# A change to a kernel

A Trainium2 kernel in raw Bass. Each change is traced through the code before it is run; then its result is given, and at the end why.

## The inputs

From the reference program:

~~~python
D_MODEL = 1024
BATCH = 1
SEQ = 512
DEPTH = 2
DEC_BATCH = 8
DEC_SEQ = 8
PAST_LEN = 256
PAGE_SIZE = 128
SSD_HEADS = 6
SSD_HEAD_DIM = 64
SSD_INNER = SSD_HEADS * SSD_HEAD_DIM
SSD_GROUPS = 2
SSD_STATE = 128
SSD_CONV = 4
SSD_CONV_DIM = SSD_INNER + 2 * SSD_GROUPS * SSD_STATE
SSD_CHUNK = 64
GLA_HEADS = 4
GLA_HEAD_K = 32
GLA_HEAD_V = 64
GLA_DK = GLA_HEADS * GLA_HEAD_K
GLA_DV = GLA_HEADS * GLA_HEAD_V
GLA_GATE_RANK = 16
GLA_TAU = 16.0
GLA_CHUNK = 16
ATT_HEADS = 6
ATT_HEAD_DIM = 64
ATT_DIM = ATT_HEADS * ATT_HEAD_DIM
DILATION_PATTERNS = ((128, 1), (512, 4), (2048, 16))
ATT_MAX_WINDOW = 2048
ATT_KEYS = DILATION_PATTERNS[0][0] // DILATION_PATTERNS[0][1] + 1
ATT_Q_BLOCK = 64
D_MIX = SSD_INNER + GLA_DV + ATT_DIM
IN_SPLITS = (SSD_INNER, SSD_CONV_DIM, SSD_HEADS,
             GLA_DK, GLA_DK, GLA_DV, GLA_DV, GLA_GATE_RANK,
             ATT_DIM, ATT_DIM, ATT_DIM)
D_IN_PROJ = sum(IN_SPLITS)
D_FF = ((8 * D_MODEL // 3 + 127) // 128) * 128
~~~

The reference program's inputs, by name, type and shape:

~~~text
x_prompt: float32 [1, 512, 1024]
x_sample: float32 [8, 8, 1024]
c_prompt: float32 [1, 1024]
c_sample: float32 [8, 1024]
state_ssd: float32 [2, 8, 6, 64, 128]
state_ssd_conv: float32 [2, 8, 3, 896]
state_gla: float32 [2, 8, 4, 32, 64]
cache_attn_k: float32 [2, 8, 256, 6, 64]
cache_attn_v: float32 [2, 8, 256, 6, 64]
w_in: float32 [2, 1024, 3222]
w_out: float32 [2, 1024, 1024]
ssd_conv_w: float32 [2, 4, 896]
ssd_conv_b: float32 [2, 896]
ssd_dt_bias: float32 [2, 6]
ssd_a_log: float32 [2, 6]
ssd_d: float32 [2, 6]
ssd_norm_w: float32 [2, 384]
gla_w_gate: float32 [2, 16, 128]
gla_b_gate: float32 [2, 128]
gla_norm_w: float32 [2, 64]
norm_w: float32 [2, 3, 1024]
w_mod: float32 [2, 1024, 9216]
b_mod: float32 [2, 9216]
ffn1_w_in: float32 [2, 1024, 5632]
ffn1_w_out: float32 [2, 2816, 1024]
ffn2_w_in: float32 [2, 1024, 5632]
ffn2_w_out: float32 [2, 2816, 1024]
norm_f: float32 [1024]
~~~

## The kernel

This version passes the check below. Parts that the changes do not touch are left out, as marked.

~~~python
import math
from contextlib import ExitStack
import concourse.bass as bass
from concourse import mybir
F32 = mybir.dt.float32
F32R = mybir.dt.float32r
I32 = mybir.dt.int32
ALU = mybir.AluOpType
ACT = mybir.ActivationFunctionType
AX = mybir.AxisListType
D = 1024
DEPTH = 2
SEQ = 512
NB, NI = 8, 8
TS = NB * NI
T = SEQ + TS
HALF = T // 2
P = 128
# ... lines 19 to 28 left out
GH, GK, GV = 4, 32, 64
GDV = GH * GV
# ... lines 31 to 35 left out
NCH = SEQ // P
NTT = NCH + 1
# ... lines 38 to 48 left out
IN_UNITS = [("gqk", O_GQ, 256), ("lr", O_LR, 128), ("gv", O_GV, 256),
# ... lines 50 to 52 left out
DT_AT = 32
# ... lines 54 to 88 left out
def program(nc, A, O):
    ctx = ExitStack()
    with ctx:
# ... lines 92 to 98 left out
        def sem(name):
            if name not in stage_sems:
                stage_sems[name] = stage_ctx.enter_context(nc.semaphore(name))
            return stage_sems[name]
# ... lines 103 to 130 left out
        PS = ctx.enter_context(nc.psum_tensor("PS", [P, 8, 512], F32))
        MASKS = (("levm", 8 * P), ("nwin", SEQ), ("ndec", PAST + TS), ("rmask", T), ("hmask", GDV), ("bd64", P), ("gts", P),
# ... lines 133 to 140 left out
        nwin, ndec, rmask, hmask, bd64, gts, tri = [mask(n) for n, _ in MASKS[1:]]
# ... lines 142 to 146 left out
        def carve(tensor, sizes, start=0):
            out, at = [], start
            for shape in sizes:
                v = tensor[:, at:at + size(shape)]
                if len(shape) == 2:
                    v = v.rearrange("p (a b) -> p a b", a=shape[0])
                elif len(shape) == 3:
                    v = v.rearrange("p (a b c) -> p a b c", a=shape[0], b=shape[1])
                out.append(v)
                at += size(shape)
            return out
# ... lines 158 to 163 left out
        def place(name, at, shape, dt=F32):
# ... lines 165 to 185 left out
        def bc(ap, axis, n):
            v = ap.unsqueeze(axis)
            shape = list(v.shape)
            shape[axis] = n
            return v.to_broadcast(shape)
# ... lines 191 to 217 left out
        def load_unit(e, n, i=0):
# ... lines 219 to 233 left out
            elif kind[0] == "in" and IN_UNITS[kind[1]][0] == "lr":
                for a, b, c0 in ((0, DT_AT, O_LR), (DT_AT, w, O_DT)):
                    e.dma_start(dst[:, :, a:b], dram_rows(A["w_in"], l)[:, :, c0:c0 + b - a]).then_inc(w_ready[n % 2], 16)
# ... lines 237 to 252 left out
        def split_hi(e, wH, n, i=0):
# ... lines 254 to 256 left out
            e.activation(slot_view(wH, n), slot_view(wslot, n), ACT.Copy).then_inc(w_hi, 1)
# ... lines 258 to 272 left out
        def out_hi(e, n):
# ... lines 274 to 276 left out
            e.activation(w[:], wslot[:, n % 2, :], ACT.Copy).then_inc(w_hi, 1)
# ... lines 278 to 331 left out
        def sum_squares(e, h, bank):
            e.matmul(PS[:, bank, 0:HALF], ones[:], half(rms, h), start=True, stop=False, skip_group_check=True)
            return e.matmul(PS[:, bank, 0:HALF], ones[:], half(sq[:, 1, :], h), start=False, stop=True,
                            skip_group_check=True)
# ... lines 336 to 339 left out
        def next_hi(e, unit):
            n, high, _ = unit
            e.wait_ge(w_ready[n % 2], 32 * (n // 2 + 1))
            e.activation(high, wslot[:, n % 2, 0:high.shape[-1]], ACT.Copy).then_inc(w_hi, 1)
# ... lines 344 to 351 left out
        with ExitStack() as st:
# ... lines 353 to 369 left out
            def _(e):
                for t in range(NCH):
                    e.dma_start(xin[:, t, :], A["x_prompt"][0, t * P:(t + 1) * P, :]).then_inc(s_in, 16)
                e.dma_start(xin[0:TS, NCH, :], A["x_sample"].rearrange("b i d -> (b i) d")).then_inc(s_in, 16)
# ... lines 374 to 412 left out
            def _(e):
                e.dma_start(cin[0:1, :], A["c_prompt"]).then_inc(s_cin, 16)
                e.dma_start(cin[1:NSEQ, :], A["c_sample"]).then_inc(s_cin, 16)
                e.dma_start(nfr[0:DT, :], A["norm_f"].rearrange("(a p) -> a p", p=P)).then_inc(s_cin, 16)
# ... lines 417 to 430 left out
                for d in range(DT):
                    e.wait_ge(s_tp, d + 1)
                    e.activation(xT[:, d, 0:SEQ], PS[:, 2 * (d % 2), :], ACT.Copy).then_inc(s_xp, 1)
                    e.activation(xT[:, d, SEQ:T], PS[:, 2 * (d % 2) + 1, 0:TS], ACT.Copy).then_inc(s_xs, 1)
# ... lines 435 to 446 left out
                for h in range(2):
                    e.activation(half(xsq[:, 0, :], h), PS[:, 2 + h, 0:HALF], ACT.Copy).then_inc(sem("part_sums_kept"), 1)
# ... lines 449 to 662 left out
        def tail_dve(e, q, m, banks, first_done, second_done, opening, before=lambda: None):
# ... lines 664 to 695 left out
        def ffn_block(l, q, k, m_gate, n0, next_units, pending):
# ... lines 697 to 699 left out
            if True:
# ... lines 701 to 766 left out
                def down_hi(e, n, i=0):
# ... lines 768 to 773 left out
                    e.activation(down_w(wqH, n), w_raw(n)[:, 0:HF * P], ACT.Copy).then_inc(w_hi, 1)
# ... lines 775 to 778 left out
                with nc.Block(no_gpsimd_drain=True) as block:
# ... lines 780 to 967 left out
                    def _(e):
                        def hi_gate(n, i, free):
                            raw_ready(e, n, i)
                            free()
                            e.activation(wqH[:, 0:2 * QW], w_raw(n)[:, 0:2 * QW], ACT.Copy).then_inc(hi, 1)
# ... lines 973 to 976 left out
                        def hi_sums():
                            e.activation(wqH[:, 2 * QW:4 * QW], sums, ACT.Copy).then_inc(hi, 1)
# ... lines 979 to 982 left out
                        def copy(g, m, dst, bank, done):
# ... lines 984 to 986 left out
                            e.activation(dst, PS[:, bank, 0:HALF], ACT.Copy).then_inc(snap, 1)
# ... lines 988 to 1037 left out
                        e.activation(wqH[:, 5 * QW:7 * QW], w_raw(n0 + 2)[:, 2 * QW:4 * QW], ACT.Copy).then_inc(w_hi, 1)
# ... lines 1039 to 1047 left out
                        def high_t(m):
                            e.wait_ge(sem(q + "t_ops"), (2, 3, 1, 4)[m])
                            e.activation(x_type(xH, XT2 + m), tb[:, m, :], ACT.Copy).then_inc(sem(q + "t_high"), 1)
# ... lines 1051 to 1351 left out
        for l in range(DEPTH):
# ... lines 1353 to 1357 left out
            (mix,) = carve(mix_t, [(DT, T)])
# ... lines 1359 to 1362 left out
            U_SIZES = [(CT, T + CONV - 1), (CT, NB, NI + CONV - 1), (CT, NTAIL)]
            U_t = own(ssd_in, "ssd_in", [P, sum(size(x) for x in U_SIZES)])
            U, Us, tail = carve(U_t, U_SIZES)
            xc = U[:, :, 0:T]
            (tiny,) = carve(small, [(14, 32)], 64)
# ... lines 1368 to 1376 left out
            glr, gv = scoped(gla_in2, "gla_in", [(1, T), (NTT, GDV)])
            gqT, gkT, glr = gqk[:, 0, :], gqk[:, 1, :], glr[:, 0, :]
            oT = gqk
# ... lines 1380 to 1392 left out
            Sn, Pr, PT = carve(att_t, [(2, SEQ), (2, SEQ), (2, NCH, P)])
            tmp_t = own(scope, q + "tmp", [P, 2 * T])
            (tmp,), ts = carve(tmp_t, [(2, T)]), Sn[:, 0, :]
# ... lines 1396 to 1408 left out
            def unit(u):
                return 2 * (u // (2 * NCH)) + u % 2, u // 2 % NCH
# ... lines 1411 to 1421 stand in the diff
            G, ga, gb, eG, qE, kE, wg = [v[:, 0, :] for v in (G, eG, kE, eG, qE, kE, wg)]
            LEVELS = [None, 0, 1, 6, 5, 4, 3, 2]
# ... lines 1424 to 1434 left out
            group_of = {k: min(n for n, g in enumerate(groups) if g[1] == k) for k in ("gqk", "lr", "gv", "aqk", "gr")}
            GATE_AT = group_of["gv"]
# ... lines 1437 to 1439 left out
            ATT_FROM = last_group[max(u for u, x in enumerate(IN_UNITS) if x[0] in ("aqk", "av"))] + 1
            CONV_ORDER = [g[4] - NJ for g in groups if g[1] == "zx" and g[4] >= NJ]
            CIN_AT = 6
            CIN_TURN = 3
            def conv_of(s):
# ... lines 1445 to 1451 stand in the diff
                n, part = divmod(s - DENSE_LAG, 2)
                return (ATT_FROM + n, part) if n >= 0 and ATT_FROM + n < NG else (None, 0)
            with nc.Block(no_gpsimd_drain=True) as block:
                @block.sync
                def _(e):
                    for dst, name in ((bias6, "ssd_dt_bias"), (alog6, "ssd_a_log"), (d6, "ssd_d")):
# ... lines 1458 to 1479 stand in the diff
                                for m in range(ATT_FROM - 2 * NTT + t, ATT_FROM, NTT):
                                    e.wait_ge(kept_by[m], kept_no[m])
                                if t < NCH:
                                    dst = O["v_p"][bass.ds(l, 1), 0, t * P:(t + 1) * P].rearrange("a t h d -> (a t) (h d)")
                                else:
                                    dst = O["v_s"][bass.ds(l, 1)].rearrange("a b i h d -> (a b i) (h d)")
                                e.dma_start(dst, av[0:P if t < NCH else TS, t, :]).then_inc(sem("v_stored"), 16)
                        load_unit(e, n)
                    e.wait_ge(sem("gla_stored"), 16 * 2 * GH)
                    e.wait_ge(sem("v_stored"), 16 * NTT)
# ... lines 1490 to 1496 stand in the diff
                    e.memset(dt_x, 0.0).then_inc(sem("dt_zero"), 1)
                    e.wait_ge(sem("gla_stored"), 16 * 2 * GH)
                    e.memset(U[:, :, 0:CONV - 1], 0.0).then_inc(sem("u_pads"), 1)
                @block.tensor
                def _(e):
                    def group(n, part=0, parts=1):
                        u, kind, form, c, m = groups[n]
                        b = bank_of(n)
                        if part == 0 and (n == 0 or groups[n - 1][0] != u):
                            e.wait_ge(w_split, u_in + u + 1)
                        if part == 0 and n >= 2:
                            e.wait_ge(kept_by[n - 2], kept_no[n - 2])
                        width = IN_UNITS[u][2]
                        w = [slot_view(x, u_in + u).rearrange("p (k n) -> p k n", k=DT) for x in (wH, wL)]
                        for kt in range(part * DT // parts, (part + 1) * DT // parts):
                            if form == "feature":
                                ins = products(e, [PS[:, b + h, 0:HALF] for h in range(2)],
                                               [x[:, kt, c * P:(c + 1) * P] for x in w],
                                               x_parts(hH, hL, kt), kt == 0, kt == DT - 1)
                            else:
                                at = kt * T + c * P
                                ins = products(e, [PS[:, b, 0:width]], [h[:, at:at + P] for h in (hH, hL)],
                                               [[x[:, kt, :] for x in w]], kt == 0, kt == DT - 1)
                        if part == parts - 1:
                            ins.then_inc(group_done, 1)
                    def gate_in():
# ... lines 1523 to 1529 left out
                        for c in range(NTT):
                            nt = P if c < NCH else TS
                            ins = e.matmul(PS[0:nt, 6, c * SH:(c + 1) * SH], glr[DT_AT:DT_AT + SH, c * P:c * P + nt],
                                           ident[DT_AT:DT_AT + SH, DT_AT:DT_AT + SH], start=True, stop=True,
                                           tile_position=(DT_AT, 0))
                        ins.then_inc(sem("dt_turned"), 1)
                    def level(n):
                        k_ = gkT if n == 0 else kx[:, n % 2, :]
                        q_ = gqT if n <= 1 else qx[:, n % 2, :]
# ... lines 1539 to 1544 left out
                        else:
                            e.wait_ge(sem("lev_qk"), LEV_QK[n])
                            e.wait_ge(sem("lev_kept"), GH * n)
                        for c in range(NCH):
                            for h in range(GH):
                                r = slice(h * GK, (h + 1) * GK)
                                ins = e.matmul(PS[:, 4 + h, c * HC:(c + 1) * HC], k_[r, c * P:(c + 1) * P],
                                               lev_columns(n, q_[r, c * P:(c + 1) * P]), start=True, stop=True,
                                               tile_position=(h * GK, 0))
                        if lev_width(n) == T:
                            for h in range(GH):
                                r = slice(h * GK, (h + 1) * GK)
                                ins = e.matmul(PS[0:TS, 4 + h, NCH * HC:NCH * HC + TS // 2], k_[r, SEQ:T],
                                               lev_columns(n, q_[r, SEQ:T]), start=True, stop=True,
                                               tile_position=(h * GK, 0))
                        ins.then_inc(sem("lev_scored"), 1)
                    def turn_ke():
                        e.wait_ge(sem("lev_kept"), GH * NLEV)
                        e.wait_ge(sem("kE_ready"), 2)
                        for c in range(NCH):
                            e.transpose(PS[:, 4, c * P:(c + 1) * P], kE[:, c * P:(c + 1) * P], ident[:])
                        e.transpose(PS[0:TS, 5, 0:P], kE[:, SEQ:T], ident[:]).then_inc(sem("kE_turned"), 1)
                    def intra(out, rows, tt, w, h):
                        return e.matmul(out, gv[rows, tt, h * GV:(h + 1) * GV], w, start=False, stop=True,
                                        skip_group_check=True)
# ... lines 1570 to 1598 stand in the diff
                                        Ws[0:TS, h, :], h)
                        ins.then_inc(sem("gla_o"), 1)
                    def gla_norm_sums():
                        for p2 in range(2):
                            e.wait_ge(sem("o_squares"), p2 + 1)
                            e.wait_ge(sem("masks_loaded"), 16)
                            for h in range(2):
                                ins = e.matmul(PS[:, 4 + 2 * p2 + h, 0:HALF], bd64[:], halves(oroot[p2])[:, h, :],
                                               start=True, stop=True)
                            ins.then_inc(sem("o_sumsq"), 1)
                    def turn_cin():
                        e.wait_ge(sem("cin_loaded"), 16)
                        e.wait_ge(sem("gla_new"), 2)
                        for c in range(CT):
                            ins = e.transpose(PS[:, 7, c * NC3:(c + 1) * NC3], cin_rows[0:NC3, c * P:(c + 1) * P],
                                              ident[0:NC3, 0:NC3])
                        ins.then_inc(sem("cin_turned"), 1)
# ... lines 1616 to 1627 stand in the diff
                        if u >= 2:
                            e.wait_ge(sem("neg_scores"), u if u % 2 == 0 else u - 1)
# ... lines 1630 to 1671 left out
                    third_group(0)
                    first_groups(1)
# ... lines 1674 to 1684 stand in the diff
                        if 0 <= n - LEV_AT < NLEV:
                            level(n - LEV_AT)
# ... lines 1687 to 1689 left out
                            gla_chunk(n - STATE_AT - 1)
                        if n == STATE_AT + 1 + NCH:
# ... lines 1692 to 1697 stand in the diff
                            group(n, part, 2)
# ... lines 1699 to 1705 stand in the diff
                        if 0 <= s - 4 < NU and s % 2 == 0:
                            values(s - 4)
# ... lines 1708 to 1711 left out
                def keep(e, n, on_scalar):
# ... lines 1713 to 1715 left out
                    def move(dst, src, f=None, scale=1.0):
                        if on_scalar:
                            return e.activation(dst, src, ACT.Copy if f is None else f, scale=scale)
# ... lines 1719 to 1724 left out
                    elif kind == "gqk":
                        if m == 0:
                            ins = move(halves(gqT), bank2(b), scale=GK ** -0.5)
                        else:
                            ins = move(halves(gkT), bank2(b))
                    elif kind == "lr":
                        move(halves(glr[0:RANK, :]), PS[0:RANK, b:b + 2, 0:HALF])
                        ins = move(halves(glr[DT_AT:DT_AT + SH, :]), PS[DT_AT:DT_AT + SH, b:b + 2, 0:HALF])
                    elif kind == "gr":
                        ins = move(halves(grT[:, m, :]), bank2(b), ACT.Silu)
                    elif kind in ("av", "gv"):
                        width = IN_UNITS[u][2]
                        dst = av[0:nt, c, m * width:(m + 1) * width] if kind == "av" else gv[0:nt, c, :]
                        ins = move(dst, PS[0:nt, b, 0:width])
                    elif m < 3:
                        ins = move(halves(zT[:, m, :]), bank2(b), ACT.Silu)
                    else:
                        t = m - 3
                        e.wait_ge(sem("gla_stored"), 16 * 2 * GH)
                        move(U[:, t, CONV - 1:CONV - 1 + HALF], PS[:, b, 0:HALF])
                        move(U[:, t, CONV - 1 + HALF:CONV - 1 + SEQ], PS[:, b + 1, 0:SEQ - HALF])
                        ins = move(Us[:, t, :, CONV - 1:],
                                   PS[:, b + 1, SEQ - HALF:HALF].rearrange("p (b i) -> p b i", i=NI))
                    ins.then_inc(kept_by[n], 1)
                @block.scalar
                def _(e):
# ... lines 1751 to 1759 left out
                    e.activation(samples_of_h(hH), ts.rearrange("p (d t) -> p d t", d=DT), ACT.Copy)\
# ... lines 1761 to 1770 left out
                    def o_copy(u):
                        h, i = unit(u)
                        r = slice((h % 2) * AD, (h % 2 + 1) * AD)
                        e.wait_ge(sem("o_done"), u + 1)
                        e.activation(aqT[r, h // 2, i * P:(i + 1) * P], PS[r, 7, 0:P], ACT.Copy)\
                            .then_inc(sem("o_kept"), 1)
                    def lev_exp(n):
# ... lines 1778 to 1790 stand in the diff
                            e.wait_ge(sem("dt_kept"), 4)
                            e.activation(dt_abs, dt_abs, ACT.Exp, scale=-1.0).then_inc(sem("dt_exp"), 1)
# ... lines 1793 to 1798 left out
                        if n == GATE_AT + 2:
                            e.wait_ge(sem("g_sum"), 1)
                            e.activation(eG, G, ACT.Exp).then_inc(sem("eG_ready"), 1)
                            e.wait_ge(sem("g_end"), 2)
                            e.activation(kE, gb, ACT.Exp, scale=-1.0).then_inc(sem("kE_exp"), 1)
# ... lines 1804 to 1808 left out
                        if n == STATE_AT:
                            e.wait_ge(sem("kE_turned"), 1)
                            e.activation(kEt[:, 0:NCH, :], PS[:, 4, :].rearrange("p (c k) -> p c k", k=P), ACT.Copy)\
                                .then_inc(sem("kEt_kept"), 1)
                            e.activation(kEt[0:TS, NCH, :], PS[0:TS, 5, 0:P], ACT.Copy).then_inc(sem("kEt_kept"), 1)
                        if n == STATE_AT + 1 + NCH:
                            e.wait_ge(sem("gla_o"), NCH + 1)
                            e.activation(oT[:, :, 0:SEQ], PS[:, 4:6, :], ACT.Copy).then_inc(sem("oT_kept"), 1)
                            e.activation(oT[:, :, SEQ:T], PS[:, 6, 0:2 * TS].rearrange("p (a t) -> p a t", a=2), ACT.Copy)\
                                .then_inc(sem("oT_kept"), 1)
                            e.wait_ge(sem("oT_kept"), 2)
                            for p2 in range(2):
                                e.activation(oroot[p2], oT[:, p2, :], ACT.Square).then_inc(sem("o_squares"), 1)
                        if n == STATE_AT + 2 + NCH:
                            for p2 in range(2):
# ... lines 1824 to 1829 stand in the diff
                        n = group_of_tile[t]
                        e.wait_ge(kept_by[n], kept_no[n])
# ... lines 1832 to 1839 left out
                        e.activation(cv[:, i % 2, SEQ:T].rearrange("p (b i) -> p b i", i=NI), Us[:, t, :, 0:NI],
                                     ACT.Identity, scale=w0, bias=cb).then_inc(sem("conv_first"), 1)
                    for s in range(NS):
                        if 1 <= s <= NU:
# ... lines 1844 to 1850 stand in the diff
                            e.wait_ge(sem("conv_done"), CONV_ORDER.index(t) + 1)
                            e.activation(xc[:, t, :], xc[:, t, :], ACT.Silu)
# ... lines 1853 to 1856 left out
                def _(e):
                    link = Link(e, q + "norm_step")
                    s3 = ts.rearrange("p (d t) -> p d t", d=DT)
                    s4 = ts.rearrange("p (d b i) -> p d b i", d=DT, i=NI)
# ... lines 1861 to 1915 left out
                    def gates():
                        e.wait_ge(sem("gate_in"), 1)
                        e.tensor_scalar(halves(G), bank2(4), cols[:, R_BGATE:R_BGATE + 1], None, ALU.add)\
                            .then_inc(sem("gate_biased"), 1)
                        e.wait_ge(sem("gate_biased"), 1)
                        absolute(e, ga, G).then_inc(sem("gate_abs"), 1)
# ... lines 1922 to 1954 left out
                    def gla_norm(p2, h):
                        r, o = oroot[p2][:, h * HALF:(h + 1) * HALF], oT[:, p2, h * HALF:(h + 1) * HALF]
                        e.wait_ge(sem("o_root"), p2 + 1)
                        gla(e.reciprocal(r, r))
                        e.tensor_tensor(o, o, r, ALU.mult).then_inc(sem("o_scaled"), 1)
                    def taps(i):
# ... lines 1961 to 1966 left out
                        for k in range(1, CONV):
# ... lines 1968 to 1974 left out
                            ins = e.scalar_tensor_tensor(out=out, in0=Us[:, t, :, k:k + NI], scalar=w, in1=cs,
# ... lines 1976 to 1979 left out
                    def gate_sums():
# ... lines 1981 to 1983 left out
                        e.tensor_tensor_scan(G, rmask[:], gb, 0.0, ALU.mult, ALU.add).then_inc(sem("g_sum"), 1)
                        e.wait_ge(sem("g_sum"), 1)
                        for a, z, w in ((0, SEQ, P), (SEQ, T, NI)):
                            g3 = G[:, a:z].rearrange("p (c t) -> p c t", t=w)
# ... lines 1988 to 1990 left out
                    def distances(n):
                        k, w = LEVELS[n], lev_width(n)
                        x, g = X[:, n % 2, 0:w], G[:, 0:w]
# ... lines 1994 to 2004 left out
                    def scaled(n):
                        k, w = LEVELS[n], lev_width(n)
                        x, k_, q_ = X[:, n % 2, 0:w], kx[:, n % 2, 0:w], qx[:, n % 2, 0:w]
# ... lines 2008 to 2020 left out
                    def lev_keep(n, h):
# ... lines 2022 to 2027 left out
                        w4 = part(W[:, h, :].rearrange("p (c t) -> p c t", t=P))
                        p4 = scores_of(PS[:, 4 + h, 0:NCH * HC], NCH)
                        m4 = part(bc(levm[:, m, :], 1, NCH))
                        if lev_width(n) == T:
                            ws = part(bc(Ws[0:TS, h, :], 1, 1))
                            ps = scores_of(PS[0:TS, 4 + h, NCH * HC:NCH * HC + TS // 2], 1)
                            ms = part(bc(levm[0:TS, m, 0:TS], 1, 1))
# ... lines 2035 to 2037 left out
                        else:
                            e.wait_ge(sem("lev_kept"), GH * (n - 1) + h + 1)
                            if lev_width(n) == T:
                                e.copy_predicated(ws, ms.bitcast(I32), ps)
                            ins = e.copy_predicated(w4, m4.bitcast(I32), p4)
                        ins.then_inc(sem("lev_kept"), 1)
# ... lines 2044 to 2072 stand in the diff
                        if n == GATE_AT + 1:
                            gate_sums()
                        if n == GATE_AT + 2:
# ... lines 2076 to 2079 left out
                        if 0 <= v < NLEV:
# ... lines 2081 to 2085 left out
                            for h in range(GH):
                                lev_keep(v, h)
                            if v == 0:
                                e.wait_ge(sem("kE_exp"), 1)
                                e.tensor_tensor(kE, kE, gkT, ALU.mult).then_inc(sem("kE_ready"), 1)
                                e.wait_ge(sem("eG_ready"), 1)
                                e.tensor_tensor(qE, eG, gqT, ALU.mult).then_inc(sem("kE_ready"), 1)
                        if n == STATE_AT:
# ... lines 2094 to 2108 stand in the diff
                        n, part = group_at(s)
                        if s < NU and s % 2 == 0:
                            negate(s)
# ... lines 2112 to 2114 left out
                        if s == CIN_TURN:
                            e.wait_ge(sem("gla_stored"), 16 * 2 * GH)
                            e.wait_ge(sem("cin_turned"), 1)
# ... lines 2118 to 2125 stand in the diff
                            taps(conv_of(s))
            scope.close()
            gla_in2.close()
# ... lines 2129 to 2159 left out
            def tok(c):
                return (slice(c * P, (c + 1) * P), P) if c < NCH else (slice(SEQ, T), TS)
            with nc.Block(no_gpsimd_drain=True) as block:
                @block.sync
                def _(e):
                    def cache(name, b):
                        return A[name][bass.ds(l, 1), b].rearrange("a (s p) h d -> p (a s) (h d)", p=P)
# ... lines 2167 to 2169 left out
                    for t in range(NTT):
                        e.wait_ge(sem("ktok_kept"), t + 1)
                        if t < NCH:
                            dst = O["k_p"][bass.ds(l, 1), 0, t * P:(t + 1) * P].rearrange("a t h d -> (a t) (h d)")
                        else:
                            dst = O["k_s"][bass.ds(l, 1)].rearrange("a b i h d -> (a b i) (h d)")
                        e.dma_start(dst, key_rows(t)[0:P if t < NCH else TS]).then_inc(sem("k_stored"), 16)
                    e.wait_ge(sem("rows_kept"), 2)
                    e.dma_start(O["conv_p"][bass.ds(l, 1), 0].rearrange("a r n -> (a r) n"),
                                rows[0:CONV - 1, :]).then_inc(sem("rows_stored"), 16)
                    e.dma_start(O["conv_s"][bass.ds(l, 1)].rearrange("a b r n -> (a b r) n"),
# ... lines 2181 to 2185 left out
                    for b in range(NB):
                        e.dma_start(h0n[:, b], A["state_ssd"][bass.ds(l, 1), b]
# ... lines 2188 to 2208 left out
                def _(e):
# ... lines 2210 to 2240 left out
                    def outputs(p):
# ... lines 2242 to 2253 left out
                        for h in range(SH):
                            j, h2 = divmod(h, 2)
# ... lines 2256 to 2279 left out
                    def old_state_out(p, b):
                        e.wait_ge(sem("h0T_kept"), b + 1)
                        for h in range(SH):
                            j, h2 = divmod(h, 2)
                            at = j * TS + b * NI
                            ins = e.matmul(PS[h2 * 64:(h2 + 1) * 64, 6, at:at + NI], h0T[:, b % 2, h * SP_:(h + 1) * SP_],
                                           EC[:, p % 2, h, b * NI:(b + 1) * NI], start=False, stop=(b == NB - 1),
                                           skip_group_check=True)
                        ins.then_inc(sem("y_done") if b == NB - 1 else sem("h0_used"), 1)
                    def new_states(half):
# ... lines 2290 to 2296 left out
                        for h in range(SH):
                            j, h2 = divmod(h, 2)
                            g = h // R3
                            ins = e.matmul(PS[h2 * 64:(h2 + 1) * 64, NEW_BANKS[j], :], xdEs[r, h * SP_:(h + 1) * SP_],
                                           Btm[r, :, g * SN:(g + 1) * SN], start=True, stop=True,
                                           tile_position=(r.start, h2 * 64))
# ... lines 2303 to 2436 left out
                def _(e):
# ... lines 2438 to 2453 left out
                    def keep_keys(b):
# ... lines 2455 to 2460 left out
                        e.activation(KT[:, b % 2, 2, :], PS[:, 3, 0:PAST], ACT.Copy).then_inc(sem("ky_kept"), 1)
                    def keep_h0(b):
# ... lines 2463 to 2465 left out
                        e.activation(h0T[:, b % 2, :], PS[:, 2 + b % 2, 0:SI], ACT.Copy).then_inc(sem("h0T_kept"), 1)
# ... lines 2467 to 2476 left out
                    for k in range(NKB + 2):
                        p, g = divmod(k, 2)
                        exps(k)
                        if k == 0:
                            e.wait_ge(sem("rows_turned"), 1)
                            e.activation(rows[0:NTAIL, 0:512], PS[0:NTAIL, 2, :], ACT.Copy).then_inc(sem("rows_kept"), 1)
# ... lines 2483 to 2517 left out
                    for kt in READY[:2]:
                        e.activation(mix_tile(0, kt), mix[:, kt, :], ACT.Copy).then_inc(sem("mix_hi"), 1)
                    e.wait_ge(sem("dec_o_turned"), 1)
                    for h2 in range(2):
                        r = slice(h2 * AD, (h2 + 1) * AD)
                        e.activation(aqT[r, :, SEQ:T].rearrange("p j (b i) -> p j b i", i=NI),
                                     PS[r, 1, 0:SI].rearrange("p (j b i) -> p j b i", j=NJ, i=16)
                                     [:, :, :, h2 * NI:(h2 + 1) * NI], ACT.Copy).then_inc(sem("dec_o_kept"), 1)
                    e.wait_ge(sem("dec_o_kept"), 2)
                    for kt in READY[2:]:
                        e.activation(mix_tile(0, kt), mix[:, kt, :], ACT.Copy).then_inc(sem("mix_hi"), 1)
# ... lines 2529 to 2535 left out
                def _(e):
# ... lines 2537 to 2539 left out
                    def steps(p):
# ... lines 2541 to 2544 left out
                        e.tensor_tensor(Gm[:, p % 2, :].rearrange("p (h t) -> p h t", t=P)[0:n, :, 0:n],
                                        bc(tri[:] if c < NCH else tri8[:], 1, SH),
                                        bc(a_[0:n, c * SH:(c + 1) * SH], 2, n), ALU.mult).then_inc(sem("gm_ready"), 1)
                    def times_dt(p):
# ... lines 2549 to 2553 left out
                        e.tensor_tensor(heads(xdt[0:n, p % 2, :]), heads(PS[0:n, 7, 0:SI]),
                                        bc(dt_[0:n, c * SH:(c + 1) * SH], 2, SP_), ALU.mult).then_inc(sem("xdt_ready"), 1)
# ... lines 2556 to 2642 left out
                    e.tensor_copy(aexp[0:TS], bc(a_[0:TS, NCH * SH:NTT * SH], 2, SP_)).then_inc(sem("aexp_ready"), 1)
# ... lines 2644 to 2712 left out
            with nc.Block(no_gpsimd_drain=True) as block:
# ... lines 2714 to 2766 left out
                def _(e):
# ... lines 2768 to 2771 left out
                    for kt in ORDER[len(READY):]:
                        e.wait_ge(sem("y_normed"), 4)
                        e.activation(mix_tile(0, kt), mix[:, kt, :], ACT.Copy).then_inc(sem("mix_rest_hi"), 1)
# ... lines 2775 to 2817 left out
        with ExitStack() as st:
            hf, yt = scoped(st, "final", [(DT, T), (NTT, D)])
            with nc.Block() as block:
# ... lines 2821 to 2864 left out
                def _(e):
                    clear_retired(e)
                    for t in range(NTT):
                        e.wait_ge(sem("y_kept0"), t + 1)
                        e.wait_ge(sem("y_kept1"), t + 1)
                        if t < NCH:
                            e.dma_start(O["y_p"][0, t * P:(t + 1) * P, :], yt[:, t, :]).then_inc(sem("y_stored"), 16)
# ... lines 2872 to 2891 left out
    arrays, ins, outs = {}, {}, {}
# ... lines 2893 to 2895 left out
        ins[name] = nc.dram_tensor(f"in_{name}", a.shape, _mybir.dt.from_np(a.dtype), kind="ExternalInput").ap()
# ... lines 2897 to 2901 left out
~~~

## The check

Each version is built for the chip and then run in the instruction-level simulator with its race detector on. The run must end, and the outputs must be finite and agree with the reference within bounds. A version can fail by a data race, a semaphore race, a deadlock, NaN or inf, wrong values, a read of memory that it has not written, or a refusal by the build. The simulator fills memory that was never written with NaN and refuses most reads of bytes that still belong to an earlier tile. The race detector takes semaphore waits and drains, with what follows from them, as order. Queue order serves between TensorE's matmuls and transposes, except in the row-tile case below; on another engine it does not order a compute instruction's write after an earlier compute instruction's read, whatever the distance. It also counts as data races, when nothing orders them, two engines on one PSUM bank and 32-partition quadrant, reads included; two matmuls from different row tiles of one tiling mode into one bank and quadrant; and two Pool instructions in which different Q7 cores both read or both write the same 16 partitions, the cores being counted from each operand's start partition. A wait on an engine's compute instruction covers its earlier compute instructions. Most reads of SBUF or PSUM bytes last written under another tensor's name are refused, padding included.

## Change 1, to the kernel above

~~~diff
--- before.py
+++ after.py
@@ -1411,11 +1411,10 @@
             scale = AD ** -0.5
             nmax, rsum = small[:, 0:NU], small[:, NU:2 * NU]
             W, kEt, wg = carve(mix_t, [(GH, SEQ), (NTT, P), (1, P)])
-            G, eG, kE, S0, St, Ws = carve(U_t, [(1, T), (1, T), (1, T), (NB, GDV), (2, GDV), (GH, TS)])
+            G, eG, kE, S0, St, Ws = carve(U_t, [(1, T), (1, T), (1, T), (NB, GV), (2, GV), (GH, TS)])
             X, qx, qE = carve(att_t, [(2, T), (2, T), (1, T)])
             kx = tmp
             (kEm,) = carve(att_t, [(NB, P)])
-            masked = qx[:, 0, 0:GDV]
             cv = tmp
             oroot = [rms[:], tmp[:, 0, :]]
             cin_rows = gv.rearrange("p c v -> p (c v)")[:, 0:CT * P]
@@ -1445,7 +1444,7 @@
                 i, odd = divmod(s - CIN_AT - 2, 2)
                 return i if not odd and 0 <= i < CT else None
             SILU_AT = {19: CONV_ORDER[:3], 21: CONV_ORDER[3:6], 23: CONV_ORDER[6:]}
-            GLA_NORM_AT = {1: ((0, 0), (0, 1)), 4: ((1, 0),), 6: ((1, 1),)}
+            GLA_NORM_AT = {2: ((0, 1),), 4: ((1, 0),), 6: ((1, 1),)}
             DENSE_LAG = 2
             NS = NU + 3
             def group_at(s):
@@ -1458,22 +1457,21 @@
                         e.dma_start(dst, A[name][bass.ds(l, 1)].to_broadcast([P, SH])).then_inc(sem("ssd_params"), 16)
                     e.dma_start(wg[0:RANK, :], A["gla_w_gate"][l]).then_inc(sem("wg_loaded"), 16)
                     e.dma_start(masks[:], mask_rows).then_inc(sem("masks_loaded"), 16)
-                    e.wait_ge(sem("gla_zero"), 2)
                     for h in range(GH):
-                        e.dma_start(S0[h * GK:(h + 1) * GK, :, h * GV:(h + 1) * GV],
-                                    A["state_gla"][l, :, h].rearrange("b k v -> k b v")).then_inc(sem("s0_loaded"), 16)
+                        e.dma_start(S0[h * GK:(h + 1) * GK], A["state_gla"][l, :, h].rearrange("b k v -> k b v"))\
+                            .then_inc(sem("s0_loaded"), 16)
                     for n in range(u_in + 2, u_out + 2):
                         if n == u_in + 4:
                             clear_retired(e)
                         if n == u_in + 11:
-                            e.wait_ge(sem("gla_state"), 2 * NCH)
+                            e.wait_ge(sem("gla_state"), NCH)
                             for h in range(GH):
-                                e.dma_start(O["gla_p"][l, 0, h], St[h * GK:(h + 1) * GK, NCH % 2, h * GV:(h + 1) * GV])\
+                                e.dma_start(O["gla_p"][l, 0, h], St[h * GK:(h + 1) * GK, NCH % 2, :])\
                                     .then_inc(sem("gla_stored"), 16)
                             e.wait_ge(sem("gla_new"), 2)
                             for h in range(GH):
                                 e.dma_start(O["gla_s"][l, :, h].rearrange("b k v -> k b v"),
-                                            S0[h * GK:(h + 1) * GK, :, h * GV:(h + 1) * GV]).then_inc(sem("gla_stored"), 16)
+                                            S0[h * GK:(h + 1) * GK]).then_inc(sem("gla_stored"), 16)
                             e.dma_start(cin_rows[0:NC3, :], A["state_ssd_conv"][bass.ds(l, 1)]
                                         .rearrange("a b r n -> (a b r) n")).then_inc(sem("cin_loaded"), 16)
                             for t in range(NTT):
@@ -1490,7 +1488,6 @@
                     e.wait_ge(sem("masks_loaded"), 16)
                 @block.gpsimd
                 def _(e):
-                    e.memset(S0[:], 0.0).then_inc(sem("gla_zero"), 1)
                     e.memset(St[:, 0, :], 0.0).then_inc(sem("gla_zero"), 1)
                     for h in (hH, hL):
                         e.memset(h[:, DT * T:].bitcast(F32), 0.0).then_inc(sem("pads_ready"), 1)
@@ -1570,29 +1567,38 @@
                     def gla_chunk(c):
                         if c == 0:
                             e.wait_ge(sem("kEt_kept"), 2)
-                            e.wait_ge(sem("gla_zero"), 2)
+                            e.wait_ge(sem("gla_zero"), 1)
                         if c >= 2:
-                            e.wait_ge(sem("gla_masked"), c - 1)
-                        e.matmul(PS[:, 6 + c % 2, 0:GDV], kEt[:, c, :], gv[:, c, :], start=True, stop=True)\
-                            .then_inc(sem("gla_local"), 1)
+                            e.wait_ge(sem("gla_state"), c - 1)
+                        for h in range(GH):
+                            ins = e.matmul(PS[h * GK:(h + 1) * GK, 6 + c % 2, 0:GV], kEt[:, c, h * GK:(h + 1) * GK],
+                                           gv[:, c, h * GV:(h + 1) * GV], start=True, stop=True, tile_position=(0, h * GK))
+                        ins.then_inc(sem("gla_local"), 1)
                         if c >= 1:
-                            e.wait_ge(sem("gla_state"), 2 * c)
-                        for p2 in range(2):
-                            e.matmul(PS[:, 4 + p2, c * P:(c + 1) * P], St[:, c % 2, p2 * P:(p2 + 1) * P],
-                                     qE[:, c * P:(c + 1) * P], start=True, stop=False, skip_group_check=True)
-                            for h2 in range(2):
-                                h = 2 * p2 + h2
-                                ins = intra(PS[h2 * GV:(h2 + 1) * GV, 4 + p2, c * P:(c + 1) * P], slice(0, P), c,
-                                            W[:, h, c * P:(c + 1) * P], h)
+                            e.wait_ge(sem("gla_state"), c)
+                        for h in range(GH):
+                            p2, h2 = divmod(h, 2)
+                            r = slice(h * GK, (h + 1) * GK)
+                            e.matmul(PS[h2 * GV:(h2 + 1) * GV, 4 + p2, c * P:(c + 1) * P], St[r, c % 2, :],
+                                     qE[r, c * P:(c + 1) * P], start=True, stop=False, skip_group_check=True,
+                                     tile_position=(h * GK, h2 * GV))
+                        for h in range(GH):
+                            p2, h2 = divmod(h, 2)
+                            ins = intra(PS[h2 * GV:(h2 + 1) * GV, 4 + p2, c * P:(c + 1) * P], slice(0, P), c,
+                                        W[:, h, c * P:(c + 1) * P], h)
                         ins.then_inc(sem("gla_o"), 1)
                     def gla_sample_out():
                         e.wait_ge(sem("s0_loaded"), 16 * GH)
-                        e.wait_ge(sem("gla_masked"), NCH)
-                        for p2 in range(2):
-                            for b in range(NB):
-                                e.matmul(PS[:, 6, p2 * TS + b * NI:p2 * TS + (b + 1) * NI], S0[:, b, p2 * P:(p2 + 1) * P],
-                                         qE[:, SEQ + b * NI:SEQ + (b + 1) * NI], start=(p2 == 0 and b == 0), stop=False,
-                                         skip_group_check=True)
+                        e.wait_ge(sem("gla_state"), NCH)
+                        for n in range(NB + 2):
+                            for h in range(GH):
+                                p2, h2 = divmod(h, 2)
+                                b = n - 2 * p2
+                                if 0 <= b < NB:
+                                    r = slice(h * GK, (h + 1) * GK)
+                                    e.matmul(PS[h2 * GV:(h2 + 1) * GV, 6, p2 * TS + b * NI:p2 * TS + (b + 1) * NI],
+                                             S0[r, b, :], qE[r, SEQ + b * NI:SEQ + (b + 1) * NI], start=(p2 == 0 and b == 0),
+                                             stop=False, skip_group_check=True, tile_position=(h * GK, h2 * GV))
                         for h in range(GH):
                             p2, h2 = divmod(h, 2)
                             ins = intra(PS[h2 * GV:(h2 + 1) * GV, 6, p2 * TS:(p2 + 1) * TS], slice(0, TS), NCH,
@@ -1616,12 +1622,13 @@
                     def gla_sample_state():
                         e.wait_ge(sem("kEm_ready"), 1)
                         e.wait_ge(sem("o_root"), 2)
-                        for n in range(NB // 2):
-                            for b in (n, n + NB // 2):
-                                r = slice(b // 4 * NB // 2 * NI, (b // 4 + 1) * NB // 2 * NI)
-                                ins = e.matmul(PS[:, 4 + b // 2, (b % 2) * GDV:(b % 2 + 1) * GDV], kEm[r, b, :],
-                                               gv[r, NCH, :], start=True, stop=True)
-                                ins.then_inc(sem("gla_new_local"), 1)
+                        for b in range(NB):
+                            r = slice(b // 4 * 32, (b // 4 + 1) * 32)
+                            for h in range(GH):
+                                ins = e.matmul(PS[h * GK:(h + 1) * GK, 7, b * GV:(b + 1) * GV], kEm[r, b, h * GK:(h + 1) * GK],
+                                               gv[r, NCH, h * GV:(h + 1) * GV], start=True, stop=True,
+                                               tile_position=(r.start, h * GK))
+                        ins.then_inc(sem("gla_new_local"), 1)
                     def scores(u):
                         h, i = unit(u)
                         r = slice((h % 2) * AD, (h % 2 + 1) * AD)
@@ -1674,11 +1681,7 @@
                     third_group(1).then_inc(group_done, 1)
                     e.wait_ge(sem("pads_ready"), 2)
                     for n in range(ATT_FROM):
-                        if n == ATT_FROM - 1:
-                            group(n, 0, 2)
-                            gla_sample_state()
-                            group(n, 1, 2)
-                        elif n >= 3:
+                        if n >= 3:
                             group(n)
                         if n == GATE_AT:
                             gate_in()
@@ -1692,6 +1695,8 @@
                             gla_sample_out()
                         if n == STATE_AT + 2 + NCH:
                             gla_norm_sums()
+                        if n == ATT_FROM - 1:
+                            gla_sample_state()
                     for s in range(NS):
                         n, part = group_at(s)
                         if n is not None:
@@ -1699,7 +1704,6 @@
                         if s == 0:
                             for m in range(ATT_FROM - 2, ATT_FROM):
                                 e.wait_ge(kept_by[m], kept_no[m])
-                            e.wait_ge(sem("gla_new"), 2)
                         if s < NU and s % 2 == 0:
                             scores(s)
                             scores(s + 1)
@@ -1778,13 +1782,14 @@
                         w = lev_width(n)
                         e.wait_ge(sem("lev_dist"), n)
                         e.activation(X[:, n % 2, 0:w], X[:, n % 2, 0:w], ACT.Exp).then_inc(sem("lev_exp"), 1)
-                    def after_group(n):
+                    def keep_group(n):
                         if on_act[n]:
                             keep(e, n, True)
+                    def split_ahead(n):
                         if n in last_group and groups[n][0] + 2 < NU_IN:
                             split_hi(e, wH, u_in + groups[n][0] + 2)
                     for n in range(ATT_FROM):
-                        after_group(n)
+                        keep_group(n)
                         if n == GATE_AT:
                             e.wait_ge(sem("gate_abs"), 1)
                             e.activation(ga, ga, ACT.Exp, scale=-1.0).then_inc(sem("gate_exp"), 1)
@@ -1824,6 +1829,7 @@
                                 e.wait_ge(sem("o_sumsq"), p2 + 1)
                                 e.activation(halves(oroot[p2]), bank2(4 + 2 * p2), ACT.Sqrt, scale=1.0 / GV, bias=epsc[:])\
                                     .then_inc(sem("o_root"), 1)
+                        split_ahead(n)
                     def first_tap(i):
                         t = CONV_ORDER[i]
                         w0, cb = convw[:, t:t + 1], cols[:, R_CONVB + t:R_CONVB + t + 1]
@@ -1844,7 +1850,8 @@
                             exps(s - 1)
                         n, part = group_at(s)
                         if part:
-                            after_group(n)
+                            keep_group(n)
+                            split_ahead(n)
                         if conv_of(s) is not None:
                             first_tap(conv_of(s))
                         for t in SILU_AT.get(s, ()):
@@ -2044,29 +2051,19 @@
                     def gla_state(c):
                         e.wait_ge(sem("gla_local"), c + 1)
                         if c >= 1:
-                            e.wait_ge(sem("gla_state"), 2 * c)
-                        e.tensor_tensor(masked, PS[:, 6 + c % 2, 0:GDV], hmask[:], ALU.mult).then_inc(sem("gla_masked"), 1)
-                        if c >= 1:
                             e.wait_ge(sem("gla_o"), c)
-                        e.tensor_scalar(St[:, (c + 1) % 2, :], St[:, c % 2, :], eG[:, (c + 1) * P - 1:(c + 1) * P], None,
-                                        ALU.mult).then_inc(sem("gla_state"), 1)
-                        e.wait_ge(sem("gla_masked"), c + 1)
-                        e.wait_ge(sem("gla_state"), 2 * c + 1)
-                        e.tensor_tensor(St[:, (c + 1) % 2, :], St[:, (c + 1) % 2, :], masked, ALU.add)\
-                            .then_inc(sem("gla_state"), 1)
-                    def after_group(n):
+                            e.wait_ge(sem("gla_state"), c)
+                        e.scalar_tensor_tensor(out=St[:, (c + 1) % 2, :], in0=St[:, c % 2, :],
+                                               scalar=eG[:, (c + 1) * P - 1:(c + 1) * P], in1=PS[:, 6 + c % 2, 0:GV],
+                                               op0=ALU.mult, op1=ALU.add).then_inc(sem("gla_state"), 1)
+                    def keep_group(n):
                         if not on_act[n]:
                             keep(e, n, False)
+                    def split_ahead(n):
                         if n in last_group and groups[n][0] + 2 < NU_IN:
                             split_lo(e, wH, wL, u_in + groups[n][0] + 2)
                     for n in range(ATT_FROM):
-                        if n == ATT_FROM - 1:
-                            e.wait_ge(sem("gla_new"), 1)
-                            e.wait_ge(sem("gla_new_local"), NB)
-                            flat = S0.rearrange("p b v -> p (b v)")
-                            e.tensor_tensor(flat, PS[:, 4:8, :].rearrange("p b n -> p (b n)"), flat, ALU.add)\
-                                .then_inc(sem("gla_new"), 1)
-                        after_group(n)
+                        keep_group(n)
                         if n == GATE_AT:
                             gates()
                             dt_in()
@@ -2094,15 +2091,23 @@
                             e.wait_ge(sem("kEt_kept"), 2)
                             e.tensor_tensor(kEm[0:TS], bc(kEt[0:TS, NCH, :], 1, NB), bc(bsel[:], 2, P), ALU.mult)\
                                 .then_inc(sem("kEm_ready"), 1)
-                            e.wait_ge(sem("gla_zero"), 2)
+                            e.wait_ge(sem("gla_zero"), 1)
                         if 0 <= n - STATE_AT - 1 < NCH:
                             gla_state(n - STATE_AT - 1)
                         if n == STATE_AT + 2 + NCH:
                             dt_out()
                         if n == STATE_AT + 1 + NCH:
                             e.wait_ge(sem("gla_o"), NCH + 1)
-                            e.tensor_tensor(S0[:], S0[:], bc(eG[:, SEQ + NI - 1:T:NI], 2, GDV), ALU.mult)\
+                            e.tensor_tensor(S0[:], S0[:], bc(eG[:, SEQ + NI - 1:T:NI], 2, GV), ALU.mult)\
                                 .then_inc(sem("gla_new"), 1)
+                        if n == ATT_FROM - 1:
+                            gla_norm(0, 0)
+                            e.wait_ge(sem("gla_new"), 1)
+                            e.wait_ge(sem("gla_new_local"), 1)
+                            flat = S0.rearrange("p b v -> p (b v)")
+                            e.tensor_tensor(flat, PS[:, 7, :], flat, ALU.add).then_inc(sem("gla_new"), 1)
+                        else:
+                            split_ahead(n)
                     for s in range(NS):
                         if 1 <= s <= NU:
                             normalize(s - 1)
@@ -2118,8 +2123,11 @@
                             e.tensor_copy(Us[:, :, :, 0:CONV - 1],
                                           PS[:, 7, 0:CT * NC3].rearrange("p (c b r) -> p c b r", c=CT, b=NB))\
                                 .then_inc(sem("cin_kept"), 1)
+                        if s == 0:
+                            split_ahead(ATT_FROM - 1)
                         if part:
-                            after_group(n)
+                            keep_group(n)
+                            split_ahead(n)
                         for p2, h in GLA_NORM_AT.get(s, ()):
                             gla_norm(p2, h)
                         if conv_of(s) is not None:
~~~

### Trace

1. Hunks in order.
- Carve: S0 becomes (NB, GV) and St (2, GV), which are 8×64 and 2×64. `masked` goes.
- `GLA_NORM_AT`: (0,0) leaves s=1 and (0,1) moves to s=2.
- Sync: the `gla_zero` wait goes. S0 loads are unmasked [32, 8, 64] per head. The `gla_state` wait becomes NCH. Stores follow the new shapes.
- Pool: the S0 memset goes.
- `gla_chunk`: local product per head in column tiles, banks 6+c%2. St product per head in row tiles, banks 4, 5.
- `gla_sample_out`: per head, row tiles, bank 6.
- `gla_sample_state`: per b and h, bank 7, one `gla_new_local` increment.
- PE loop: the last group is no longer split, and sample_state follows it. The `gla_new` wait at s==0 goes.
- ACT and DVE: after_group is split into keep_group and split_ahead, moved later.
- DVE: `gla_state` is one scalar_tensor_tensor. S0 is updated from bank 7. gla_norm(0,0) moves to n == ATT_FROM-1.

2. Space and shapes. S0 was 8×256 columns and is 8×64; St was 2×256 and is 2×64. U_t is sized by U_SIZES, so the smaller carve still fits. Head h owns partitions 32h to 32h+31 and all 64 value columns, so no cross-head block exists to be zeroed. The four loads `S0[h * GK:(h + 1) * GK]` write partitions 0-31, 32-63, 64-95 and 96-127, all eight b. Every S0 byte is therefore written before `e.wait_ge(sem("s0_loaded"), 16 * GH)` lets PE read it. On DVE the wait is `gla_o` at NCH+1, whose last increment follows that PE wait.

3. `gla_zero`. The remaining increment is one, for St[:, 0, :]. PE waits 1 in chunk 0 and DVE waits 1 at STATE_AT. In the printed code the count agrees.

4. Local product. Does any pair collide? For h=0..3 the stationary operand is `kEt[:, c, h*32:(h+1)*32]`, K=128, M=32, tile (0, 32h), output partitions 32h, bank 6+c%2, 64 columns. All use row tile 0, in distinct quadrants. At c=2 bank 6 is rewritten after `gla_state` >= 1, and that increment is on the DVE instruction which read bank 6 at c=0. At c=3 it is >= 2 for bank 7. That closes reuse.

5. DVE recurrence. State c=0 reads St[0] and bank 6 and writes St[1]. State c=1 waits `gla_local` 2, `gla_o` 1, `gla_state` 1, reads St[1] and bank 7, and writes St[0]. PE chunk 0 was the reader of St[0], and `gla_o` 1 covers it. State c=3 waits `gla_o` 3 and writes St[0], the slot NCH%2 that the store reads. The instruction has one PSUM tensor input, and its scalar eG is a [P,1] SBUF operand, which is legal. Final count 4 = NCH, matching the sync wait and the sample_out wait.

6. St product in `gla_chunk`. h=0: rows 0-31, output partitions 0-63, bank 4. h=1: rows 32-63, partitions 64-127, bank 4. h=2: rows 64-95, partitions 0-63, bank 5. h=3: rows 96-127, partitions 64-127, bank 5. No two row tiles meet in one bank and quadrant. Each start=True clears only its own two quadrants, then the four intra products add with start=False onto set bits. Intra uses K=128, another tiling mode, so the same-mode collision rule does not name that pair. Chunk c+1 waits `gla_state` c+1; that DVE step waits `gla_o` c only, but `gla_local` c+2 comes from a PE instruction later than chunk c. No same-mode pair meets even without that link, because head h always returns to its own bank and quadrants.

7. Correction to step 6: chunk c+1 waits `gla_state` >= c+1, an increment made by state(c), whose waits are `gla_local` c+1 and `gla_o` c. The conclusion rests on head h keeping its own bank and quadrants, which the loop shows.

8. `gla_sample_out`. Do two row tiles meet in bank 6? All four heads write `PS[h2 * GV:(h2 + 1) * GV, 6, ...]`.
- n=0: h=0 b=0, tile (0,0), partitions 0-63, columns 0-7. h=1 b=0, tile (32,64), partitions 64-127.
- n=1: the same two with b=1. p2=1 gives b=-1 and is skipped.
- n=2: h=0 b=2, tile (0,0), partitions 0-63, columns 16-23. h=1 b=2, tile (32,64). h=2 b=0, tile (64,0), partitions 0-63, columns 64-71. h=3 b=0, tile (96,64), partitions 64-127.
- n=5: h=0 b=5 and h=2 b=3 again share partitions 0-63.
- n=9: only h=2 and h=3, with b=7.

At n=2, h=0 (row tile 0) and h=2 (row tile 64) are both K=32, M=64, one tiling mode, in bank 6, quadrants 0 and 1. h=1 and h=3 pair likewise in quadrants 2 and 3. The columns are disjoint, but the PSUM page of the Trainium skill says a collision goes by bank and quadrant, and that different row tiles of one mode there raise PSUM_COLLISION at four or more fp32 columns. Each matmul writes eight. The waits are `s0_loaded` and `gla_state`, both before the loop; none stands inside it. The stagger of two trips orders nothing, since queue order does not serve across row tiles. The old form used all 128 rows, with no row tiles. This is a data race on every schedule.

9. `gla_sample_state`. b=0..3 use `r` = 0-31 and b=4..7 use 32-63, every output in bank 7 with partitions 32h. b=3 h=0 is tile (0,0), quadrant 0. b=4 h=0 is tile (32,0), quadrant 0, same bank, four matmuls later with no wait between. It is the same fault again. The old code put b<4 in banks 4, 5 and b>=4 in banks 6, 7.

10. Remaining places. The update reads `PS[:, 7, :]`, 512 columns = 8×64, after `gla_new_local` 1 and `gla_new` 1; the shapes agree. The dropped `gla_new` wait at s==0: turn_cin, the printed bank 7 writer, still waits `gla_new` 2. Its issue place and the bodies of values and products are left out.

11. Deadlock by reordering. Splits run two units ahead, so PE's next group does not need the one delayed to the end of trip n. On DVE the last split moves to s==0 after negate(0), and group_at(0) gives None, so PE can issue scores(0) first. No cycle appears in the printed lines.

12. Weighing. Shapes, St and S0 ownership, counts and single-PSUM operands hold up. The first fault met is in gla_sample_out of layer 0, bank 6, heads 0 and 2 and heads 1 and 3. The second is bank 7 in gla_sample_state. Both are certain on every schedule, because no wait exists between the pairs. Nothing printed suggests an earlier refusal. The forecast is a data race reported on PSUM bank 6.

Verdict before the run: it fails with a data race (chance of passing: 4 in 100).

### Result

The version failed with a data race.

~~~text
PsumBankConflict: PSUM bank conflict (core 0): PE WRITE(PS) and the earlier PE WRITE(PS) both use PSUM bank 6, partitions 0-31, and nothing orders them: the earlier instruction is PE instruction #4232 and engine PE is only synchronized with PE instructions through #4195. PSUM collision: two Tensor Engine matmuls from different row tiles (stationary operands at SBUF partitions 0 and 64, tiling mode 32x64) write the same PSUM bank quadrant (partitions 0-63 and 0-63) without ordering. The PE array runs different row tiles of one tiling mode concurrently; on trn2 this is NRT error 1004 (PSUM_COLLISION) at 4 or more fp32 columns per matmul and silently wrong sums at 1-2 columns.
Prior Instruction I-5671 :  PE Matmult out=[dt.float32@PS_set+3088:[[4096, 64], [1, 8]]] in=[dt.float32@att_prompt_0_set+2832:[[3072, 32], [1, 8]], dt.float32@ssd_in_0_set+1856:[[4858, 32], [1, 64]]] start_tensor_calc=False stop_tensor_calc=False tile_size=(32, 64) tile_position=(0, 0) 
Current Instruction I-5673 :  PE Matmult out=[dt.float32@PS_set+3136:[[4096, 64], [1, 8]]] in=[dt.float32@att_prompt_0_set+199424:[[3072, 32], [1, 8]], dt.float32@ssd_in_0_set+312640:[[4858, 32], [1, 64]]] start_tensor_calc=False stop_tensor_calc=False tile_size=(32, 64) tile_position=(64, 0) 
~~~

## Trying a fix

Step 8 found it: the message's PE writes to bank 6, positions (0, 0) and (64, 0), size 32x64, output offsets 3088 and 3136, are heads 0 and 2 at b=2 and b=0. Bank 7 is free there. Step 9's pair needs a wait.

~~~diff
--- before.py
+++ after.py
@@ -1597,10 +1597,10 @@
                                 if 0 <= b < NB:
                                     r = slice(h * GK, (h + 1) * GK)
-                                    e.matmul(PS[h2 * GV:(h2 + 1) * GV, 6, p2 * TS + b * NI:p2 * TS + (b + 1) * NI],
-                                             S0[r, b, :], qE[r, SEQ + b * NI:SEQ + (b + 1) * NI], start=(p2 == 0 and b == 0),
+                                    e.matmul(PS[h2 * GV:(h2 + 1) * GV, 6 + p2, b * NI:(b + 1) * NI],
+                                             S0[r, b, :], qE[r, SEQ + b * NI:SEQ + (b + 1) * NI], start=(b == 0),
                                              stop=False, skip_group_check=True, tile_position=(h * GK, h2 * GV))
                         for h in range(GH):
                             p2, h2 = divmod(h, 2)
-                            ins = intra(PS[h2 * GV:(h2 + 1) * GV, 6, p2 * TS:(p2 + 1) * TS], slice(0, TS), NCH,
+                            ins = intra(PS[h2 * GV:(h2 + 1) * GV, 6 + p2, 0:TS], slice(0, TS), NCH,
                                         Ws[0:TS, h, :], h)
                         ins.then_inc(sem("gla_o"), 1)
@@ -1624,4 +1624,7 @@
                         e.wait_ge(sem("o_root"), 2)
                         for b in range(NB):
+                            if b == NB // 2:
+                                ins.then_inc(sem("gla_new_local"), 1)
+                                e.wait_ge(sem("gla_new_local"), 1)
                             r = slice(b // 4 * 32, (b // 4 + 1) * 32)
                             for h in range(GH):
@@ -1820,5 +1823,5 @@
                             e.wait_ge(sem("gla_o"), NCH + 1)
                             e.activation(oT[:, :, 0:SEQ], PS[:, 4:6, :], ACT.Copy).then_inc(sem("oT_kept"), 1)
-                            e.activation(oT[:, :, SEQ:T], PS[:, 6, 0:2 * TS].rearrange("p (a t) -> p a t", a=2), ACT.Copy)\
+                            e.activation(oT[:, :, SEQ:T], PS[:, 6:8, 0:TS], ACT.Copy)\
                                 .then_inc(sem("oT_kept"), 1)
                             e.wait_ge(sem("oT_kept"), 2)
@@ -2104,5 +2107,5 @@
                             gla_norm(0, 0)
                             e.wait_ge(sem("gla_new"), 1)
-                            e.wait_ge(sem("gla_new_local"), 1)
+                            e.wait_ge(sem("gla_new_local"), 2)
                             flat = S0.rearrange("p b v -> p (b v)")
                             e.tensor_tensor(flat, PS[:, 7, :], flat, ALU.add).then_inc(sem("gla_new"), 1)
~~~

Each head then owns one bank and two quadrants in gla_sample_out. `gla_state` at NCH frees bank 7, and the squares follow the copy that reads banks 6 and 7. In gla_sample_state a wait parts the row tiles, and the DVE wait of 2 counts both increments. Each bank needs its own start at b == 0, which the patch gives. The risk left is a second fault behind the first, likely in the left-out attention bodies or the moved splits. Chance of passing: 80 in 100.

The patched version passed the check.

The run confirms the whole patch in the simulator; it was not run on a chip. It cures both pairs: separate banks in `gla_sample_out`, and a wait between row tiles 0 and 32 in `gla_sample_state`. The patch gives up the overlap of `b` 3 and `b` 4 on PE there, and keeps the change's row and column tiles. The words "Step 9's pair needs a wait" are too strict: separate banks for `b` 0 to 3 and `b` 4 to 7, as the code before change 1 had, would also part the row tiles. No hunk was tested alone. The second fault the forecast feared did not appear.

## Why change 1 failed

The deciding rule is that two different row tiles of one tiling mode may not write one PSUM bank and quadrant unordered. It comes from the PSUM page of the Trainium skill, and the message agrees. Before change 1 each of the matmuls with `S0` in `gla_sample_out` read all 128 rows of `S0` and `qE`, so it had no row tiles there. A chip would be harmed: each matmul writes 8 columns, and the skill page gives error 1004 at 4 or more.

The trace in hindsight. The forecast before the first run was right, and step 8 decided it. Step 6 suggests a link that does not exist: it brings `gla_local` c+2 into the chain behind chunk c+1, but `gla_state(c)` waits only `gla_local` c+1 and, for c ≥ 1, `gla_o` c and `gla_state` c. Step 7 corrected this before the run, and the conclusion of step 6 does not rest on it.

Step 9 named a second fault in bank 7. The first run stopped before it, and the patched version orders that pair, so no run reported it.

Step 6's row tiles in `gla_chunk` and step 5's single recurrence instruction stand unchanged in the patched version, which passed; that settles them for the checker. Steps 10 and 11 rested partly on left-out bodies (`values`, `products`); the patched version shows no race or deadlock there in the simulator.

To carry over. When full-height matmuls are split into per-head row tiles, list for each PSUM bank and quadrant which row tiles write it. Two row tiles of one mode need separate banks or quadrants, or an order between them from a semaphore wait or a drain; disjoint columns or staggered issue do not help.
